# A change to a kernel

A Trainium2 kernel in Tile. Each change is traced through the code before it is run; then its result is given, and at the end why.

## The inputs

From the reference program:

~~~python
D_MODEL = 1024
BATCH = 1
SEQ = 1024
DEPTH = 1
GRID_W = 64
CTX_LEN = 256
MLSTM_HEADS = 4
MLSTM_DH = 128
MLSTM_W = MLSTM_HEADS * MLSTM_DH
MLSTM_CHUNK = 64
QK_CONV = 3
N_GATES = 4 * MLSTM_HEADS
ATTN_HEADS = 8
KV_HEADS = 2
ATTN_DH = 64
ATTN_W = ATTN_HEADS * ATTN_DH
KV_W = KV_HEADS * ATTN_DH
GQA_GROUP = ATTN_HEADS // KV_HEADS
WINDOW = 128
ATTN_BLOCK = 128
ROPE_BASE = 10000.0
ROPE_AXIS_PAIRS = ATTN_DH // 4
MIX_W = MLSTM_W + ATTN_W
IN_SPLITS = (2 * MLSTM_W, 3 * MLSTM_W, 4 * MLSTM_W, 4 * MLSTM_W + N_GATES,
             4 * MLSTM_W + N_GATES + ATTN_W, 4 * MLSTM_W + N_GATES + ATTN_W + KV_W)
IN_COLS = 4 * MLSTM_W + N_GATES + ATTN_W + 2 * KV_W
D_FF = 2816
FFN_CONV = 3
EPS = 1e-6
kernel_name = 'hymba_mlstm_swa_convglu_dit'
_drawn_inputs = setup_inputs
def setup_inputs(seed: int = 0) -> dict:
    key = jax.random.key(seed)
    ks = jax.random.split(key, 20)
    nrm = lambda k, shape, s: jax.random.normal(k, shape, jnp.float32) * s
    f_bias = jnp.linspace(3.0, 6.0, MLSTM_HEADS, dtype=jnp.float32)
    zero_h = jnp.zeros((MLSTM_HEADS,), jnp.float32)
    gate_base = jnp.stack([zero_h, f_bias, zero_h, f_bias]).reshape(-1)
    return {
        'x': nrm(ks[0], (BATCH, SEQ, D_MODEL), 1.0),
        'c': nrm(ks[1], (BATCH, D_MODEL), 1.0),
        'ctx': nrm(ks[2], (BATCH, CTX_LEN, D_MODEL), 1.0),
        'c_ctx': nrm(ks[3], (D_MODEL,), 1.0),
        'w_ada': nrm(ks[4], (DEPTH, D_MODEL, 6 * D_MODEL), 0.5 * D_MODEL ** -0.5),
        'b_ada': nrm(ks[5], (DEPTH, 6 * D_MODEL), 0.02),
        'norm_mix': 1.0 + nrm(ks[6], (DEPTH, D_MODEL), 0.02),
        'norm_ffn': 1.0 + nrm(ks[7], (DEPTH, D_MODEL), 0.02),
        'w_in': nrm(ks[8], (DEPTH, D_MODEL, IN_COLS), D_MODEL ** -0.5),
        'gate_b': gate_base[None, :] + nrm(ks[9], (DEPTH, N_GATES), 0.1),
        'qk_conv_w': nrm(ks[10], (DEPTH, QK_CONV, 2 * MLSTM_W), QK_CONV ** -0.5),
        'qk_conv_b': nrm(ks[11], (DEPTH, 2 * MLSTM_W), 0.02),
        'mlstm_norm': 1.0 + nrm(ks[12], (DEPTH, MLSTM_W), 0.02),
        'attn_sink': nrm(ks[13], (DEPTH, ATTN_HEADS), 0.5),
        'w_out': nrm(ks[14], (DEPTH, MIX_W, D_MODEL), MIX_W ** -0.5),
        'w_up': nrm(ks[15], (DEPTH, D_MODEL, 2 * D_FF), D_MODEL ** -0.5),
        'ffn_conv_w': nrm(ks[16], (DEPTH, FFN_CONV, D_FF), FFN_CONV ** -0.5),
        'ffn_conv_b': nrm(ks[17], (DEPTH, D_FF), 0.02),
        'w_down': nrm(ks[18], (DEPTH, D_FF, D_MODEL), D_FF ** -0.5),
        'final_norm': 1.0 + nrm(ks[19], (D_MODEL,), 0.02),
    }
def setup_inputs(seed=0):
    import zlib
    import numpy as np
    out = dict(_drawn_inputs(seed))
    spreads = {}
    factors = {'ctx': 3.172,
     'norm_mix': 8.0,
     'norm_ffn': 8.0,
     'qk_conv_b': 173.944,
     'mlstm_norm': 32.398,
     'attn_sink': 8.0,
     'ffn_conv_b': 23.414,
     'final_norm': 22.655}
    for name, (base, spread) in spreads.items():
        noise = np.random.default_rng([zlib.crc32(name.encode()), seed]).standard_normal(out[name].shape)
        drawn = base * np.exp(spread * noise) if base else spread * noise
        out[name] = jnp.asarray(drawn.astype(out[name].dtype))
    for name, factor in factors.items():
        out[name] = (out[name] * factor).astype(out[name].dtype)
    return out
~~~

## The kernel

This version passes the check below. Parts that the changes do not touch are left out, as marked.

~~~python
from contextlib import ExitStack
import numpy as np
import concourse.bass as bass
import concourse.tile as tile
from concourse import mybir
F32 = mybir.dt.float32
F32R = mybir.dt.float32r
BF16 = mybir.dt.bfloat16
AF = mybir.ActivationFunctionType
ALU = mybir.AluOpType
AX = mybir.AxisListType
PSUM = bass.MemoryType.PSUM
DRAM = bass.MemoryType.DRAM
P = 128
D = 1024
KT = D // P
SEQ = 1024
CTX = 256
NL = SEQ // P
NC = CTX // P
NCH = NL + NC
H = 4
DH = 128
AH = 8
KVH = 2
ADH = 64
FF = 2816
NF = FF // P
EPS = 1e-6
BIG = 1e30
XW = 272
PB = 6
RATE = 1.4
RATE3 = 0.37
QB = 2
GC = (-1, 1, 3, 5)
NA = 1
LAG = 2
LW3 = 12
FN = 7
TN = 5
SA = 2
LW = 5
WBS = (4, 4, 5, 6)
HB = 4
XB = 4
CUT = 4
MV = ((1, 3), (3,), (1, 3))
SP = {}
# ... lines 50 to 52 left out
    SP[_n] = (_o, _o + _w)
    _o += _w
NSP = _o
RW = {}
# ... lines 57 to 60 left out
NRW = _o
def build(tc, I, out, dbg=None):
    nc = tc.nc
    dbg = dbg or {}
    V, S, G, T = nc.vector, nc.scalar, nc.gpsimd, nc.tensor
    top = ExitStack()
    cp = top.enter_context(tc.tile_pool(name="cp", bufs=1))
    ident = cp.tile([P, P], F32, name="ident")
    identr = cp.tile([P, P], F32R, name="identr")
    identb = cp.tile([P, P], BF16, name="identb")
    ones = cp.tile([P, P], F32, name="ones")
    amask = cp.tile([P, 2, P], BF16, name="amask")
    nsink = cp.tile([P, AH], F32, name="nsink")
    sp = cp.tile([P, NSP], F32, name="sp")
    ada2 = cp.tile([P, 32], F32, name="ada2")
    scc = cp.tile([P, KT], F32, name="scc")
    eps_t = cp.tile([P, 1], F32, name="eps_t")
    cp.tile([P, 24], F32, name="pad")
    def spc(n, i=0, w=1):
        a = SP[n][0] + i
        return sp[:, a:a + w]
    def rwc(n, i=0, w=None):
        a, b = RW[n]
        return rw[:, a + i:(b if w is None else a + i + w)]
    nc.sync.dma_start(sp[:], I["sp"])
    nc.sync.dma_start(ident[:], I["cst"][:, 0])
    def dump(name, ap):
        if name in dbg:
            nc.sync.dma_start(dbg[name], ap)
    kvp = top.enter_context(tc.tile_pool(name="kvp", bufs=1, space=DRAM))
    kv_d = kvp.tile([NCH, P, 2 * P], F32, name="kv_d")
    q_d = kvp.tile([NL, P, AH, P], F32, name="q_d")
    row_d = kvp.tile([32, P], F32, name="row_d")
    x2_d = [kvp.tile([P, D], F32, name=f"x2_d{b}") for b in range(NL)]
    act_d = [kvp.tile([P, SEQ], F32, name=f"act_d{m}") for m in range(NF)]
    rstk = ExitStack()
    rp = rstk.enter_context(tc.tile_pool(name="rp", bufs=1, side="right"))
    ym = rp.tile([P, NL, 512], F32, name="ym")
    p1 = ExitStack()
    hps = [p1.enter_context(tc.tile_pool(name=f"hp{n}", bufs=1)) for n in range(2)]
    hl_ = lambda n: [hps[n].tile([P, KT, 512], F32R, name=f"hl{n}{i}", tag=f"hl{n}{i}") for i in range(2)]
    hl = [hl_(0)]
    cstk = ExitStack()
    sr = cstk.enter_context(tc.tile_pool(name="sr", bufs=2, side="right"))
    hcp = cstk.enter_context(tc.tile_pool(name="hcp", bufs=1, side="right"))
    hc = [hcp.tile([P, KT, CTX], F32R, name=f"hc{i}") for i in range(2)]
    def hsl(part, kt, c):
        if c < NC:
            return hc[part][:, kt, c * P:(c + 1) * P]
        c -= NC
        return hl[c // 4][part][:, kt, c % 4 * P:(c % 4 + 1) * P]
    st = p1.enter_context(tc.tile_pool(name="st", bufs=2))
    def load_split(src, w, rawf=None):
        hi, lo = (st.tile([P, KT, XW], F32R, name=n, tag=n)[:].rearrange("p a b -> p (a b)")[:, :KT * w]
                  .rearrange("p (k f) -> p k f", k=KT) for n in ("wh", "wl"))
        for q in range(2):
            ks = slice(4 * q, 4 * q + 4)
            raw = rawf() if rawf else sr.tile([P, 4, XW], F32, name="wr", tag="wr")
            nc.sync.dma_start(raw[:, :, :w], src[:, ks, :])
            S.copy(hi[:, ks, :w], raw[:, :, :w])
            V.tensor_tensor(out=lo[:, ks, :w], in0=raw[:, :, :w], in1=hi[:, ks, :w].bitcast(F32), op=ALU.subtract)
        return hi, lo
    pdk, pkk, plk, pa_ = (ExitStack() for _ in range(4))
    pd = pdk.enter_context(tc.tile_pool(name="pd", bufs=2, space=PSUM, side="right"))
    pk = pkk.enter_context(tc.tile_pool(name="pk", bufs=1, space=PSUM))
    pl = plk.enter_context(tc.tile_pool(name="pl", bufs=4, space=PSUM))
    xp = p1.enter_context(tc.tile_pool(name="xp", bufs=2))
    gates = xp.tile([P, NCH, 16], F32, name="gates", bufs=1)
    tri = xp.tile([P, 2, P], F32, name="tri", bufs=1)
    bigr = xp.tile([P, 2, P], F32R, name="bigr", bufs=1)
    rw = xp.tile([P, 536], F32, name="rw", bufs=1)
    rope = xp.tile([P, 2, NL, ADH], F32, name="rope", bufs=1)
    p0 = ExitStack()
    xt = p0.enter_context(tc.tile_pool(name="xt", bufs=1))
    xin = p0.enter_context(tc.tile_pool(name="xin", bufs=XB))
    xT = xt.tile([P, KT, NCH * P], F32, name="xT")
    ssum = xt.tile([P, NCH], F32, name="ssum")
    rstd = xt.tile([P, NCH], F32, name="rstd")
    sc = xt.tile([P, 2 * KT], F32, name="sc")
    arow = ym[:, 1]
    scp = ym[:, 2, 0:32 * KT].rearrange("p (k j) -> p k j", k=KT)
    sel = xt.tile([P, 2], F32, name="sel")
    modG = xt.tile([P, KT, 2], F32, name="modG")
    modS = xt.tile([P, KT, 2], F32, name="modS")
# ... lines 145 to 153 left out
    def x_load(c):
        xis[c] = xin.tile([P, D], F32, name="xi", tag="xi")
        src = I["ctx"][c * P:(c + 1) * P, :] if c < NC else I["x"][(c - NC) * P:(c - NC + 1) * P, :]
        nc.sync.dma_start(xis[c][:], src)
    def x_norm(c):
        xi = xis[c]
        S.activation(ym[:, 0].bitcast(BF16), xi[:], AF.Square, accum_out=ssum[:, c:c + 1])
        S.activation(rstd[:, c:c + 1], ssum[:, c:c + 1], AF.Sqrt, bias=eps_t[:], scale=1.0 / D)
        V.reciprocal(rstd[:, c:c + 1], rstd[:, c:c + 1])
        V.tensor_scalar(out=xi[:], in0=xi[:], scalar1=rstd[:, c:c + 1], scalar2=None, op0=ALU.mult)
    def x_trans(c):
        xi = xis.pop(c)
        for q in range(2):
            pts[c, q] = pl.tile([P, 4, P], F32, name="pt", tag="l")
            for k in range(4):
                kt = 4 * q + k
                T.transpose(pts[c, q][:, k, :], xi[:, kt * P:(kt + 1) * P], ident[:])
    def x_evac(c):
        for q, e in enumerate((S.copy, V.tensor_copy)):
            e(xT[:, 4 * q:4 * q + 4, c * P:(c + 1) * P], pts.pop((c, q))[:])
    def bc(ap, n):
        return ap.unsqueeze(2).broadcast_to([ap.shape[0], ap.shape[1], n])
    pas = {}
    def ada_piece(n, q, cut=1):
        if q == 0:
            pas[n] = pd.tile([P, 512], F32, name="pa", tag="d")
        pa = pas[n]
        if n == 1:
            wt = st.tile([P, KT, XW], F32R, name="wt", tag=("wh", "wl")[q])
            wa = wt[:].rearrange("p a b -> p (a b)")[:, 0:2048].bitcast(F32).rearrange("p (k f) -> p k f", k=4)
        else:
            if q == 0:
                was[n] = hps[1].tile([P, KT, 512], F32, name="wa", tag=("hl10", "hl11")[n == 2])
            wa = was[n][:, 4 * q:4 * q + 4]
        w = 4 // cut
        for i in range(cut):
            r0 = 512 * q + P * w * i
            nc.sync.dma_start(
                wa[:, w * i:w * i + w], I["w_ada"][r0:r0 + P * w, 512 * n:512 * n + 512].rearrange("(k p) f -> p k f", p=P))
        for k in range(4):
            T.matmul(pa[32 * k:32 * k + 32], scp[:, 4 * q + k], wa[:, k, :], start=q == 0, stop=q == 1)
        if q == 1:
            S.copy(arow, pa[:])
    was = {}
    def ada_vec(n):
        pm = pl.tile([P, 512], F32, name="pm", tag="l")
        for j in range(4):
            T.matmul(pm[:, 2 * j:2 * j + 2], arow[:, j * P:(j + 1) * P], sel[:], start=True, stop=True)
        half, dst = n % 2, (modS, modG)[n // 2]
        k4 = slice(4 * half, 4 * half + 4)
        V.tensor_tensor(out=dst[:, k4], in0=pm[:, 0:8].rearrange("p (j c) -> p j c", j=4),
                        in1=bc(spc(("bsh_a", "bsc_a")[n // 2], 4 * half, 4), 2), op=ALU.add)
        if n >= 2:
            V.scalar_tensor_tensor(out=dst[:, k4], in0=dst[:, k4], scalar=1.0, in1=bc(spc("nmix", 4 * half, 4), 2),
                                   op0=ALU.add, op1=ALU.mult)
    def modulate(half, grp):
        t0, w, j, dst = ((0, 256, 1, hc), (256, 512, 0, hl[0]), (768, 512, 0, hl[-1]))[grp]
        hhs = {}
        kts = [kt for kt in range(4 * half, 4 * half + 4)]
        kts.sort(key=lambda kt: kt % 4 not in MV[grp])
        for kt in kts:
            hhs[kt] = xin.tile([P, 512], F32, name="hh", tag="hh", bufs=HB)[:, :w]
            eng = V if kt % 4 in MV[grp] else G
            eng.tensor_scalar(out=hhs[kt], in0=xT[:, kt, t0:t0 + w], scalar1=modG[:, kt, j:j + 1],
                              scalar2=modS[:, kt, j:j + 1], op0=ALU.mult, op1=ALU.add)
        for kt in kts:
            S.copy(dst[0][:, kt, 0:w], hhs[kt])
            V.tensor_tensor(out=dst[1][:, kt, 0:w], in0=hhs[kt],
                            in1=dst[0][:, kt, 0:w].bitcast(F32), op=ALU.subtract)
    def mm3(ps, st_hi, st_lo, mv_hi, mv_lo, first, last):
        T.matmul(ps, st_hi, mv_hi, start=first, stop=False)
        T.matmul(ps, st_hi, mv_lo, start=False, stop=False)
        T.matmul(ps, st_lo, mv_hi, start=False, stop=last)
    pxs = {}
    def px_mm(c, kts):
        if kts[0] == 0:
            pxs[c] = pd.tile([P, 512], F32, name="px", tag="d")
        px = pxs[c]
        for kt in kts:
            mm3(px[:, :XW], hsl(0, kt, c), hsl(1, kt, c), wX[0][:, kt, :], wX[1][:, kt, :], kt == 0, kt == KT - 1)
    def px_out(c):
        px = pxs.pop(c)
        V.tensor_tensor(out=gates[:, c, :], in0=px[:, 0:16], in1=rwc("gate_b"), op=ALU.add)
        kv = xp.tile([P, 2 * P], F32, name="kv", tag="kv", bufs=3)
        if c < NC:
            S.copy(kv[:], px[:, 16:XW])
        else:
            S.copy(kv[:, P:], px[:, 16 + P:XW])
            kr = xp.tile([P, P], F32, name="kr", tag="kr")
            S.copy(kr[:], px[:, 16:16 + P])
            ta = xp.tile([P, 2, P], F32, name="ta", tag="ta", bufs=1)
            for i in range(2):
                G.tensor_tensor(out=ta[:, i].rearrange("p (h e) -> p h e", h=KVH),
                                in0=kr[:].rearrange("p (h e) -> p h e", h=KVH),
                                in1=rope[:, i, c - NC].unsqueeze(1).broadcast_to([P, KVH, ADH]), op=ALU.mult)
            tv = ta[:].rearrange("p i (a s j) -> p i a s j", s=2, j=16)
            kvv = kv[:, :P].rearrange("p (a s j) -> p a s j", s=2, j=16)
            G.tensor_tensor(out=kvv[:, :, 0], in0=tv[:, 0, :, 0], in1=tv[:, 1, :, 1], op=ALU.subtract)
            G.tensor_tensor(out=kvv[:, :, 1], in0=tv[:, 1, :, 0], in1=tv[:, 0, :, 1], op=ALU.add)
        nc.sync.dma_start(kv_d[c], kv[:])
    K0, K1 = range(4), range(4, 8)
    with tc.manual_schedule(engines={mybir.EngineType.PE, mybir.EngineType.DVE, mybir.EngineType.Activation, mybir.EngineType.Pool}):
        ada_piece(0, 0, cut=CUT)
        x_load(0); x_norm(0)
        ada_piece(0, 1)
        x_load(1); x_trans(0); x_norm(1); x_evac(0)
        ada_piece(2, 0)
        ada_vec(0)
        x_load(2); x_trans(1); x_norm(2); x_evac(1)
        ada_piece(2, 1)
        x_load(3); x_trans(2); x_norm(3); x_evac(2)
        ada_piece(1, 0)
        ada_vec(2)
        modulate(0, 0)
        x_load(4); x_trans(3); x_norm(4); x_evac(3)
        wX = load_split(I["w_x"], XW)
        ada_piece(1, 1)
        x_load(5); x_trans(4); x_norm(5); x_evac(4)
        ada_piece(3, 0)
        ada_vec(1)
        x_trans(5); x_evac(5)
        modulate(0, 1)
        ada_piece(3, 1)
        ada_vec(3)
        x_load(6); x_norm(6)
        nc.sync.dma_start(rw[:], I["rw"][0:1, 0:536].broadcast_to([P, 536]))
        px_mm(0, K0)
        px_mm(1, K0)
        modulate(1, 0)
        x_trans(6); x_evac(6)
        x_load(7); x_norm(7)
        hl.append(hl_(1))
        px_mm(0, K1); px_out(0)
        modulate(1, 1)
        px_mm(1, K1); px_out(1)
        x_trans(7); x_evac(7)
        nc.sync.dma_start(tri[:], I["cst"][:, 1:3])
        x_load(8); x_norm(8)
        nc.sync.dma_start(rope[:], I["rope"])
        px_mm(2, range(8)); px_out(2)
        x_trans(8); x_evac(8)
        x_load(9); x_norm(9)
        px_mm(3, range(8)); px_out(3)
        x_trans(9); x_evac(9)
        modulate(0, 2)
        wkq = load_split(I["w_h"][0, 0], 256)
        px_mm(4, range(8)); px_out(4)
        modulate(1, 2)
        px_mm(5, range(8)); px_out(5)
        bigf = xin.tile([P, D], F32, name="bigf", tag="xi")[:].rearrange("p (a b c) -> p a b c", a=4, b=2)
        nc.sync.dma_start(bigf[:, 0], I["cst"][:, 3:5])
# ... lines 305 to 311 left out
        for c in range(6, NCH):
            px_mm(c, range(8)); px_out(c)
    p0.close()
    mstk = ExitStack()
    gp = mstk.enter_context(tc.tile_pool(name="gp", bufs=1))
    qk = mstk.enter_context(tc.tile_pool(name="qk", bufs=2))
    tp = mstk.enter_context(tc.tile_pool(name="tp", bufs=2))
    astk = ExitStack()
    ap2 = astk.enter_context(tc.tile_pool(name="ap2", bufs=2))
    def g80(name, dt=F32):
        return gp.tile([P, 2, NCH, H], dt, name=name)
# ... lines 323 to 326 left out
    rr = gp.tile([40, 2, P], F32, name="rr")
    cm = gp.tile([40, 2, P], F32, name="cm")
    dg = gp.tile([40, 2, 40], F32, name="dg")
# ... lines 330 to 332 left out
    M_ = lf
# ... lines 334 to 336 left out
    def gate_chain():
# ... lines 338 to 353 left out
        pg = pl.tile([P, 512], F32, name="pg", tag="l")
# ... lines 355 to 361 left out
        pr = pl.tile([P, 512], F32, name="pr", tag="l")
# ... lines 363 to 370 left out
        pc = pl.tile([P, 512], F32, name="pc", tag="l")
# ... lines 372 to 396 left out
    def conv(dst, ps, w, cb):
        S.activation(dst, ps[:, :w], AF.Identity, bias=spc("qkc", cb + 3), scale=spc("qkc", cb + 1))
        V.scalar_tensor_tensor(out=dst[:, 1:w], in0=ps[:, 0:w - 1], scalar=spc("qkc", cb), in1=dst[:, 1:w],
                               op0=ALU.mult, op1=ALU.add)
        V.scalar_tensor_tensor(out=dst[:, 0:w - 1], in0=ps[:, 1:w], scalar=spc("qkc", cb + 2), in1=dst[:, 0:w - 1],
                               op0=ALU.mult, op1=ALU.add)
    def silu(dst, ps, w):
        S.activation(ps[:, :w], dst, AF.Tanh)
        V.scalar_tensor_tensor(out=dst, in0=ps[:, :w], scalar=1.0, in1=dst, op0=ALU.add, op1=ALU.mult)
    marks = []
    def heads():
        return (qk.tile([P, NCH * P], F32, name="kT", tag="kT"), qk.tile([P, SEQ], F32, name="qT", tag="qT"),
                qk.tile([P, NCH, DH + 1], F32, name="va", tag="va"))
    def dense(h, wkq, wvo, kT, qT, va):
        def kq(which):
            pp = pk.tile([P, SEQ], F32, name="pp", tag="pp")
            pc_ = pd.tile([P, 512], F32, name="pc_", tag="d") if which == 0 else None
# ... lines 414 to 435 left out
        def vo(b):
            pv = pd.tile([P, 512], F32, name="pv", tag="d")
            for kt in range(KT):
                mm3(pv[:, :256], hsl(0, kt, NC + b), hsl(1, kt, NC + b), wvo[0][0][:, kt, :256], wvo[0][1][:, kt, :256],
                    kt == 0, kt == KT - 1)
                if kt % 2:
                    yield 0.64
            S.copy(va[:, NC + b, 0:DH], pv[:, 0:DH])
            marks.append(V.tensor_copy(ym[:, b, h * DH:(h + 1) * DH], pv[:, DH:2 * DH]).ins)
            while later:
                silu(*later.pop())
# ... lines 447 to 450 left out
        pc_ = pd.tile([P, 512], F32, name="pc_", tag="d")
# ... lines 452 to 456 left out
        vct = xp.tile([P, CTX], F32, name="vct", tag="kv", bufs=3)
# ... lines 458 to 461 left out
        pt = pl.tile([P, 512], F32, name="pt", tag="l")
# ... lines 463 to 474 left out
    def mlstm(h, kT, qT, va):
        cbk = tp.tile([P, NL, DH + 1], F32, name="cbk", tag="cbk", bufs=1)
        kwf = tp.tile([P, NCH - 1, DH], F32, name="kwf", tag="kwf", bufs=1)
        hid = tp.tile([P, NL, DH], F32, name="hid", tag="hid", bufs=1)
        hss = tp.tile([P, NL], F32, name="hss", tag="hss")
# ... lines 480 to 483 left out
        def tr(c):
            pn = pl.tile([P, 512], F32, name="pn", tag="l")
            T.transpose(pn[:, 0:P], kT[:, c * P:(c + 1) * P], ident[:])
            kwb = None
            if c != NC:
                kwb = tp.tile([P, DH], F32, name="kwb", tag="kwb", bufs=3)
                kins[0] = S.activation(kwb[:], pn[:, 0:P], AF.Copy, scale=g1(gw, 1, c)).ins
            if c < NCH - 1:
                V.tensor_scalar(out=kwf[:, c], in0=pn[:, 0:P], scalar1=g1(gw, 0, c), scalar2=None, op0=ALU.mult)
            return pn, kwb
# ... lines 494 to 498 left out
        for i, c in enumerate(order[1][:-1]):
# ... lines 500 to 505 left out
            if c == 1:
                nx = tp.tile([P, E1], F32, name="cst", tag="cst")[:]
# ... lines 508 to 528 left out
        def step(c, ps):
            T.matmul(ps, kwf[:, c], va[:, c], start=True, stop=True)
            nx = tp.tile([P, E1], F32, name="cst", tag="cst")
            if cf[0] is None:
                V.tensor_copy(nx[:], ps)
            else:
                V.scalar_tensor_tensor(out=nx[:], in0=cf[0], scalar=g1(gd, 0, c), in1=ps, op0=ALU.mult, op1=ALU.add)
            cf[0] = nx[:]
        def first(c):
            b = c - NC
            dm = tp.tile([P, 4, P], F32R, name="dm", tag="dm")
# ... lines 540 to 542 left out
            pe = pl.tile([P, 512], F32, name="pe", tag="l")
# ... lines 544 to 548 left out
            ee = tp.tile([P, 2, P], F32, name="ee", tag="ee")
# ... lines 550 to 554 left out
        def second(c, ee):
            b = c - NC
            qs = qT[:, b * P:(b + 1) * P]
            pj = pl.tile([P, 512], F32, name="pj", tag="l")
            pi = pl.tile([P, 512], F32, name="pi", tag="l")
# ... lines 560 to 565 left out
            nm = tp.tile([P, 2, E1], F32, name="nm", tag="nm")
# ... lines 567 to 569 left out
            dn = tp.tile([P, 2], F32, name="dn", tag="dn")
# ... lines 571 to 577 left out
        for c in range(NC):
            pn = pl.tile([P, 512], F32, name="pn", tag="l")
# ... lines 580 to 589 left out
        def finish():
            S.activation(hss[:], hss[:], AF.Sqrt, bias=eps_t[:], scale=1.0 / DH)
            V.reciprocal(hss[:], hss[:])
            for b in range(NL):
                V.scalar_tensor_tensor(out=yv[:, b], in0=hid[:, b], scalar=hss[:, b:b + 1], in1=yv[:, b],
                                       op0=ALU.mult, op1=ALU.mult)
# ... lines 596 to 599 left out
    onesr = gp.tile([P, P], F32R, name="onesr")
    V.tensor_copy(onesr[:], ones[:])
    def ada_second(n):
        acc = ap2.tile([P, 512], F32, name="acc", tag="acc")
        for kt in range(KT):
            w2 = ap2.tile([P, 512], F32, name="w2", tag="w2")
# ... lines 606 to 612 left out
        pq = pl.tile([P, 512], F32, name="pq", tag="l")
# ... lines 614 to 617 left out
    def ada_next():
        if ada_todo:
            g = ada_second(ada_todo.pop(0))
            next(g)
            if ada_prev:
                next(ada_prev.pop())
            ada_prev.append(g)
        elif ada_prev:
            next(ada_prev.pop())
    def row(i):
        return row_d[8 * i:8 * i + 8, :].rearrange("(o a) b -> o (a b)", o=1).broadcast_to([P, D])
    def kprep(c):
        kb = xp.tile([P, KVH, 2, ADH], F32, name="kb", tag="kv", bufs=3)
        for i in range(2):
            nc.sync.dma_start(kb[:, :, i], kv_d[c][:, 0:P].rearrange("p (g e) -> p g e", g=KVH))
        yield
        pt = pO.tile([P, 512], F32, name="po", tag="o") if c % 2 else pU.tile([P, 2 * P], F32, name="u", tag="u")
        for g in range(KVH):
            T.transpose(pt[:, g * P:(g + 1) * P], kb[:, g].rearrange("p a e -> p (a e)"), ident[:])
        pv = pt[:, 0:256].rearrange("p (g s) -> p g s", g=KVH)
        hi, lo = (kT2[i][:, :, c * P:(c + 1) * P] for i in range(2))
        S.copy(hi, pv)
        V.tensor_tensor(out=lo, in0=pv, in1=hi.bitcast(F32), op=ALU.subtract)
    def qproj(i, b):
        px = pd.tile([P, 512], F32, name="px", tag="d")
# ... lines 643 to 647 left out
        if i == 0:
            zs.append(pq.tile([P, 2, 2 * P], F32, name="z", tag="p_", bufs=PB, padded_shape=[P, 2, 320]))
        qt = zs[b][:, i]
        S.activation(qt, px[:, :256], AF.Copy, scale=float(ADH) ** -0.5)
        ta = xp.tile([P, 2 * P], F32, name="ta3", tag="ta", bufs=1)
# ... lines 653 to 660 left out
    def qtrans(i, b):
        qs = pq.tile([P, 4, 2, ADH], F32R, name="qs", tag="qs", bufs=3)
        qh = zs[b][:, i].rearrange("p (h e) -> p h e", h=4)
        S.copy(qs[:, :, 0], qh)
        V.tensor_tensor(out=qs[:, :, 1], in0=qh, in1=qs[:, :, 0].bitcast(F32), op=ALU.subtract)
        yield
        pt = pl.tile([P, 512], F32, name="pt", tag="l")
        for j in range(4):
            T.transpose(pt[:, j * P:(j + 1) * P].bitcast(F32R), qs[:, j].rearrange("p a e -> p (a e)"), identr[:])
        QT = pq.tile([P, 4, P], F32R, name="QTo", tag="QTo", bufs=2)
        S.copy(QT[:], pt[:].rearrange("p (j q) -> p j q", j=4))
        nc.sync.dma_start(q_d[b][:, 4 * i:4 * i + 4, :], QT[:].bitcast(F32))
    def load_wo(kt, eng, pool, tag=None):
        raw = wm.tile([P, D], F32, name="wor", tag="wor", bufs=2)
        nc.sync.dma_start(raw[:], I["w_out"][kt * P:(kt + 1) * P, :])
        eng.tensor_tensor(out=raw[:], in0=raw[:], in1=rga[:], op=ALU.mult)
        hi, lo = (w4(F32R, "wo4") if tag else pool.tile([P, D], F32R, name=f"wo{n}{kt}") for n in "hl")
        S.copy(hi[:], raw[:])
        V.tensor_tensor(out=lo[:], in0=raw[:], in1=hi[:].bitcast(F32), op=ALU.subtract)
        return hi, lo
    def load_vv(k):
        raw = wm.tile([P, D], F32, name="wor", tag="wor", bufs=2)
        rv = raw[:, 0:5 * P].rearrange("p (c e) -> p c e", c=5)
        nc.sync.dma_start(rv, kv_d[5 * k:5 * k + 5, :, P:].rearrange("c p e -> p c e"))
        rv = rv.rearrange("p c (g e) -> p c g e", g=KVH)
        vh, vl = (vv[:, 5 * k:5 * k + 5, :, j * ADH:(j + 1) * ADH] for j in range(2))
        S.copy(vh, rv)
        V.tensor_tensor(out=vl, in0=rv, in1=vh.bitcast(F32), op=ALU.subtract)
    QTs = {}
    def load_q(b):
        QTs[b] = wm.tile([P, AH, P], F32R, name="QT", tag="QT", bufs=2)
        return nc.sync.dma_start(QTs[b][:].bitcast(F32), q_d[b]).ins
    zs, wos, kgens, loads = [], [], [], []
    qpend = []
    def push(g):
        next(g)
        qpend.append(g)
        if len(qpend) > LAG:
            next(qpend.pop(0), 0)
    qseq = [(i, b) for h_ in range(2) for i in range(2) for b in range(4 * h_, 4 * h_ + 4)]
    def qgen():
        for t, (i, b) in enumerate(qseq):
            yield from qproj(i, b)
            if t:
                push(qtrans(*qseq[t - 1]))
            for _ in range(-(-len(kgens) // max(2 * NL - 1 - t, 1))):
                push(kgens.pop(0))
            if loads:
                loads.pop(0)()
            if t == 2 * NL - 2:
                load_q(0)
# ... lines 712 to 726 left out
    for h in range(H):
# ... lines 728 to 730 left out
        else:
            wq = [load_split(I["w_q"][0], 256)]
            late = lambda: wq.append(load_split(I["w_q"][1], 256, lambda: pq.tile([P, 4, 256], F32, name="wr", tag="rga")))
# ... lines 734 to 736 left out
            prw = pl.tile([P, 512], F32, name="prw", tag="l")
            T.transpose(prw[:32, 0:P], ada2[:], ident[:])
            arw = ap2.tile([P, 512], F32, name="arw", tag="w2")
# ... lines 740 to 743 left out
            pq = rstk.enter_context(tc.tile_pool(name="pq", bufs=1, side="right"))
# ... lines 745 to 748 left out
        with tc.manual_schedule(engines={mybir.EngineType.PE}):
            rate = RATE if nh else RATE3
            for n, _ in enumerate(mlstm(h, *cur)):
                if n == (LW if nh else LW3):
                    late()
                    if h == H - 1:
                        rga = pq.tile([P, D], F32, name="rga", tag="rga")
# ... lines 756 to 765 left out
            if nh is None:
                mstk.close()
                plk.close()
                pl = pT = pa_.enter_context(tc.tile_pool(name="pT", bufs=2, space=PSUM))
                pO = pa_.enter_context(tc.tile_pool(name="pO", bufs=1, space=PSUM))
                pU = pa_.enter_context(tc.tile_pool(name="pU", bufs=1, space=PSUM))
                wm = rstk.enter_context(tc.tile_pool(name="wm", bufs=1, side="right"))
                kT2 = [wm.tile([P, KVH, NCH * P], F32R, name=f"kT2{i}") for i in range(2)]
                vv = wm.tile([P, NCH, KVH, P], F32R, name="vv")
# ... lines 775 to 785 left out
    yp = p2.enter_context(tc.tile_pool(name="yp", bufs=1))
    yTa = yp.tile([P, 4, SEQ], F32, name="yTa")
    wop = p2.enter_context(tc.tile_pool(name="wop", bufs=1))
    pb_ = ExitStack()
    t3 = pb_.enter_context(tc.tile_pool(name="t3", bufs=2, reuse_waits="tile"))
    xs = {}
    lastk = ExitStack()
    lw = lastk.enter_context(tc.tile_pool(name="lw", bufs=6))
    w4 = lambda dt, n: lw.tile([P, D], dt, name=n, tag="w4")
    x2t = lambda: lw.tile([P, D], F32, name="x2", tag="x2", bufs=2)
    t2 = pa_.enter_context(tc.tile_pool(name="t2", bufs=2))
    def wout_m(b):
        pt = pT.tile([P, 512], F32, name="pt", tag="l")
# ... lines 799 to 801 left out
        ph = t2.tile([P, 512], F32R, name="ymh", tag="ymh", bufs=1)
        pl_ = t2.tile([P, 512], F32R, name="yml", tag="yml", bufs=1)
# ... lines 804 to 809 left out
        for n in range(2):
            ns = slice(512 * n, 512 * n + 512)
            po = pO.tile([P, 512], F32, name="po", tag="o")
# ... lines 813 to 820 left out
    def wout_f(b):
        bs = slice(b * P, (b + 1) * P)
        yh = t2.tile([P, 4, P], F32R, name="yh", tag="ymh", bufs=1)
        yl = t2.tile([P, 4, P], F32R, name="yl", tag="yml", bufs=1)
        xb = t3.tile([P, D], F32, name="x2", tag="x2")
# ... lines 826 to 831 left out
        for n in range(2):
            ns = slice(512 * n, 512 * n + 512)
            po = pO.tile([P, 512], F32, name="po", tag="o")
# ... lines 835 to 841 left out
    class Pair:
        def __init__(self, b, g, r):
            self.b, self.g, self.r = b, g, r
            self.lb, self.hb = max(b - 1, 0), min(b + 1, NL - 1)
            self.nb = self.hb - self.lb + 1
            self.nk = CTX + self.nb * P
            self.nkb = 2 + self.nb
            self.h0 = 4 * g + 2 * r
            self.nm, self.ss = (t2.tile([P, 2], F32, name=n, tag=n, bufs=4) for n in ("nm2", "ss"))
            self.p, self.sv, self.pt, self.ph, self.pl = [None] * 2, [None] * 2, [None] * 3, [None] * 3, [None] * 3
        def S(self, j):
            b, g, nb = self.b, self.g, self.nb
            QT = QTs[b]
            h = self.h0 + j
            sps = pSs[j][0].tile([P, 1024], F32, name="sps", tag=pSs[j][1])
# ... lines 857 to 867 left out
        def mxo(self, j):
            V.tensor_reduce(out=self.nm[:, j:j + 1], in_=self.sv[j], axis=AX.X, op=ALU.max, negate=True)
            V.tensor_tensor(out=self.nm[:, j:j + 1], in0=self.nm[:, j:j + 1], in1=nsink[:, self.h0 + j:self.h0 + j + 1],
                             op=ALU.min)
        def ex(self, j):
            self.p[j] = pq.tile([P, 640], F32, name="p_", tag="p_", bufs=PB)
            S.activation(self.p[j][:, :self.nk], self.sv[j], AF.Exp, bias=self.nm[:, j:j + 1], scale=1.0,
                         accum_out=self.ss[:, j:j + 1])
        def nrm(self):
            sk = t2.tile([P, 2], F32, name="sk", tag="sk", bufs=4)
            V.tensor_tensor(out=sk[:], in0=self.nm[:], in1=nsink[:, self.h0:self.h0 + 2], op=ALU.subtract)
            S.activation(sk[:], sk[:], AF.Exp)
            V.tensor_tensor(out=self.ss[:], in0=self.ss[:], in1=sk[:], op=ALU.add)
            V.reciprocal(self.ss[:], self.ss[:])
            for j in range(2):
                w = slice(0, self.nk)
                G.tensor_scalar(out=self.p[j][:, w], in0=self.p[j][:, w], scalar1=self.ss[:, j:j + 1],
                                scalar2=1.0, op0=ALU.mult, op1=ALU.mult)
        def kr(self, i):
            return range(2 * i, min(2 * i + 2, self.nkb))
        def tr(self, i):
            if not self.kr(i):
                return
            self.pt[i] = pT.tile([P, 512], F32, name="pt", tag="l")
            for kk, kb in enumerate(self.kr(i)):
                for j in range(2):
                    T.transpose(self.pt[i][:, (2 * kk + j) * P:(2 * kk + j + 1) * P], self.p[j][:, kb * P:(kb + 1) * P],
                                ident[:])
        def hi(self, i):
            w = len(self.kr(i)) * 2 * P
            if w:
                self.ph[i] = pq.tile([P, 512], F32R, name="ph", tag="qs", bufs=3)
                S.copy(self.ph[i][:, :w], self.pt[i][:, :w])
        def lo(self, i):
            w = len(self.kr(i)) * 2 * P
            if w:
                self.pl[i] = pq.tile([P, 512], F32R, name="pl_", tag="QTo", bufs=2)
                V.tensor_tensor(out=self.pl[i][:, :w], in0=self.pt[i][:, :w], in1=self.ph[i][:, :w].bitcast(F32),
                                op=ALU.subtract)
        def pv(self, i):
            if i == 0:
                self.u = pU.tile([P, 2 * P], F32, name="u", tag="u")
            last = self.nkb - 1
            for m, part in enumerate((self.ph, self.pl)):
                for kk, kb in enumerate(self.kr(i)):
                    c = kb if kb < NC else self.lb + kb
                    T.matmul(self.u[:], vv[:, c, self.g], part[i][:, kk * 2 * P:(kk + 1) * 2 * P],
                             start=kb + m == 0, stop=kb == last and m == 1)
        def y1(self):
            self.ut = t2.tile([P, P], F32, name="ut", tag="ut", bufs=2)
            S.copy(self.ut[0:64], self.u[64:128, 0:P])
            S.copy(self.ut[64:128], self.u[0:64, P:2 * P])
        def y2(self):
            u, ut = self.u, self.ut
            yf = yTa[:, 2 * self.g + self.r, self.b * P:(self.b + 1) * P]
            V.tensor_tensor(out=yf[0:64], in0=u[0:64, 0:P], in1=ut[0:64], op=ALU.add)
            V.tensor_tensor(out=yf[64:128], in0=u[64:128, P:2 * P], in1=ut[64:128], op=ALU.add)
# ... lines 925 to 932 left out
    pSs = [(pk, "pp"), (pa_.enter_context(tc.tile_pool(name="pS", bufs=1, space=PSUM, side="right")), "s")]
    pairs = [(b, g, r) for b in range(NL) for g in range(KVH) for r in range(2)]
    live = {}
# ... lines 936 to 938 left out
    for t in range(len(pairs) + 2):
# ... lines 940 to 947 left out
        def slot(k=1.0):
            global_debt[0] += rate * k
            while fill and global_debt[0] >= 1.0:
                global_debt[0] -= 1.0
                try:
                    next(fill[0])
                except StopIteration:
                    fill.pop(0)
# ... lines 956 to 959 left out
        A = live.get(t, null)
        B = live.get(t - 1, null)
        C = live.get(t - 2, null)
# ... lines 963 to 1000 left out
    eW = top.enter_context(tc.tile_pool(name="eW", bufs=1, side="right", reuse_waits="tile"))
    hbp = rst2.enter_context(tc.tile_pool(name="hbp", bufs=1, side="right", reuse_waits="tile"))
    hB = [hbp.tile([P, 7, 4, 512], F32R, name=f"hB{i}") for i in range(2)]
    tbk = ExitStack()
    tbp = tbk.enter_context(tc.tile_pool(name="tbp", bufs=1, side="right", reuse_waits="tile"))
    B11, B21, B22, T1, T2, T3, T4 = range(7)
    def split2(hi, lo, src):
        S.copy(hi, src)
        V.tensor_tensor(out=lo, in0=src, in1=hi.bitcast(F32), op=ALU.subtract)
    er = eW.tile([P, 2, 512], F32, name="er")
    e0 = [eW.tile([P, 2, 512], F32R, name=f"e0{n}") for n in "hl"]
# ... lines 1012 to 1015 left out
    pA = pu.enter_context(tc.tile_pool(name="pA", bufs=2, space=PSUM, reuse_waits="tile"))
    pTk = ExitStack()
    pT = pTk.enter_context(tc.tile_pool(name="pT2", bufs=4, space=PSUM, reuse_waits="tile"))
    pOk = ExitStack()
    pO = pOk.enter_context(tc.tile_pool(name="pO2", bufs=2, space=PSUM, reuse_waits="tile"))
    ys, hns, rs, pts, raws, tbs = ({} for _ in range(6))
    sub = lambda e, o, x, y: e.tensor_tensor(out=o, in0=x, in1=y, op=ALU.subtract)
    yslice = lambda b: yTa[:, :, b * P:(b + 1) * P]
    def ysplit_h(b, eng=G):
        ys[b] = [t3.tile([P, 4, P], F32R, name=f"y{n}", tag=f"y{n}", bufs=3 if n == "h" else 2) for n in "hl"]
        eng.copy(ys[b][0][:], yslice(b)) if eng is S else eng.tensor_copy(ys[b][0][:], yslice(b))
    def ysplit_l(b):
        sub(V, ys[b][1][:], yslice(b), ys[b][0][:].bitcast(F32))
    def load_x(b):
        xs[b] = t3.tile([P, D], F32, name="x2", tag="x2")[:]
        nc.sync.dma_start(xs[b], x2_d[b][:])
    def wout_n(b, n):
        ns = slice(512 * n, 512 * n + 512)
        po = pO.tile([P, 512], F32, name="po", tag="o")
        yh, yl = ys[b]
        for kt in range(4):
            mm3(po[:], yh[:, kt], yl[:, kt], wos[4 + kt][0][:, ns], wos[4 + kt][1][:, ns], kt == 0, kt == 3)
        return lambda: V.tensor_tensor(out=xs[b][:, ns], in0=po[:], in1=xs[b][:, ns], op=ALU.add)
    def sq(b, n):
        if n == 0:
            hns[b] = t3.tile([P, D], F32, name="hn", tag="hn")
            rs[b] = t3.tile([P, 3], F32, name="r2", tag="r2")
        ns = slice(512 * n, 512 * n + 512)
        S.activation(hns[b][:, ns], xs[b][:, ns], AF.Square, accum_out=rs[b][:, n:n + 1])
        if n == 1:
            V.tensor_scalar(out=rs[b][:, 2:3], in0=rs[b][:, 0:1], scalar1=1.0 / D, scalar2=EPS, op0=ALU.mult, op1=ALU.add)
            S.activation(rs[b][:, 0:1], rs[b][:, 1:2], AF.Sqrt, bias=rs[b][:, 2:3], scale=1.0 / D)
    def norm_b(b, halves=False):
        V.reciprocal(rs[b][:, 0:1], rs[b][:, 0:1])
        if halves:
            S.activation(hns[b][:, 0:512], xs[b][:, 0:512], AF.Copy, scale=rs[b][:, 0:1])
            V.tensor_scalar(out=hns[b][:, 512:D], in0=xs[b][:, 512:D], scalar1=rs[b][:, 0:1], scalar2=None, op0=ALU.mult)
        else:
            S.activation(hns[b][:], xs[b], AF.Copy, scale=rs[b][:, 0:1])
    def trans(b):
        w = 2 if b == 4 else 4
        pts[b] = [pT.tile([P, 4, P], F32, name="pt", tag="t") for _ in range(KT // w)]
        if b == 4:
            pts[b] = pts[b][2:] + pts[b][:2]
        for kt in (4, 5, 6, 7, 0, 1, 2, 3) if b == 4 else range(KT):
            T.transpose(pts[b][kt // w][:, kt % w], hns[b][:, kt * P:(kt + 1) * P], ident[:])
    def evac(b):
        w = KT // len(pts[b])
        raws[b] = (tbp.tile([P, 2, 4, P], F32, name="raw00") if b == 0 else
                   er[:].rearrange("p a (k t) -> p a k t", k=4) if b == 4 else
                   tbp.tile([P, 2, 4, P], F32, name="raw", tag=f"raw{b // 4}", bufs=2 - b // 4))
        for kt in (4, 5, 6, 7, 0, 1, 2, 3) if b == 4 else range(KT):
            ga, sh = ada2[:, 16 + kt:17 + kt], ada2[:, 8 + kt:9 + kt]
            o, i_ = raws[b][:, kt // 4, kt % 4], pts[b][kt // w][:, kt % w]
            if kt // w % 2 == 0:
                S.activation(o, i_, AF.Identity, bias=sh, scale=ga)
            else:
                V.tensor_scalar(out=o, in0=i_, scalar1=ga, scalar2=sh, op0=ALU.mult, op1=ALU.add)
    def split(eng, b, blk, w, src, defer=False):
        ts = slice(b % 4 * P, b % 4 * P + P)
        hi, lo = (hB[i][:, blk:blk + w, :, ts] for i in range(2))
        (V.tensor_copy if defer else S.copy)(hi, src)
        rest = lambda: sub(eng, lo, src, hi.bitcast(F32))
        return rest if defer else rest()
    def sum1(b):
        sub(V, raws[b - 4][:, 0], raws[b][:, 0], raws[b - 4][:, 0])
    def sum2(b):
        tbs[b] = tbp.tile([P, 1, 4, P], F32, name="tb", tag="tb", bufs=2)
        sub(V, tbs[b][:, 0], raws[b][:, 1], raws[b - 4][:, 0])
    def sum34(b):
        sub(G, raws[b][:, 0], raws[b][:, 1], raws[b][:, 0])
        sub(G, raws[b - 4][:, 1], raws[b - 4][:, 1], tbs[b][:, 0])
    split_t1 = lambda b: split(V, b, T1, 1, raws[b - 4][:, 0:1])
    split_t2 = lambda b: split(V, b, T2, 1, tbs[b][:])
    def split34(b):
        split(V, b, T3, 1, raws[b][:, 0:1])
        split(V, b, T4, 1, raws[b - 4][:, 1:2])
    def prod(ps, wt, j, blk, first, last, kts=range(4)):
        for kt in kts:
            ks = slice(kt * P, kt * P + P)
            for (sw, part) in ((0, 0), (0, 1), (1, 0)):
                T.matmul(ps[:], wt[sw][:, j, ks], hB[part][:, blk, kt, :], start=first and kt == 0 and sw + part == 0,
                         stop=last and kt == 3 and sw == 1, skip_group_check=not first)
# ... lines 1099 to 1114 left out
        pp = order[i - 2] if i > 1 else 0 if i == 1 else None
# ... lines 1116 to 1126 left out
        lo = split(V if b == last else G, pp, B11, 2, raws[pp][:], True) if pp is not None and pp < 4 else None
# ... lines 1128 to 1149 left out
    ps_a = pA.tile([P, 512], F32, name="pa", tag="a")
# ... lines 1151 to 1159 left out
    a0p = top.enter_context(tc.tile_pool(name="a0p", bufs=1, reuse_waits="tile"))
    ar0 = a0p.tile([P, 512], F32, name="ar0")
    a0 = [a0p.tile([P, 512], F32R, name=f"a0{n}") for n in "hl"]
    f = ExitStack()
    fr = f.enter_context(tc.tile_pool(name="fr", bufs=1, reuse_waits="tile"))
    fw = f.enter_context(tc.tile_pool(name="fw", bufs=5, reuse_waits="tile"))
    add = lambda e, o, x, y: e.tensor_tensor(out=o, in0=x, in1=y, op=ALU.add)
    def load_R(m):
        R = fr.tile([P, 7, 512], F32, name="R", tag="R")
        nc.sync.dma_start(R[:, 0:4], I["w_up"][m].rearrange("p q k f -> p q (k f)"))
        return R
    def wsplit(R, i, w, eng=V):
        wt = [fw.tile([P, w, 512], F32R, name=f"w{n}{w}", tag=f"w{n}{w}", bufs=5 if w == 2 else 2) for n in "hl"]
        S.copy(wt[0][:], R[:, i:i + w])
        sub(eng, wt[1][:], R[:, i:i + w], wt[0][:].bitcast(F32))
        return wt
    def load_up(m):
        R = load_R(m)
        add(V, R[:, 4], R[:, 3], R[:, 2])
        sub(V, R[:, 5], R[:, 4], R[:, 0])
        sub(G, R[:, 3], R[:, 0], R[:, 3])
        sub(G, R[:, 6], R[:, 1], R[:, 5])
        return [wsplit(R, 0, 2), wsplit(R, 4, 2), wsplit(R, 2, 2), wsplit(R, 6, 1)]
    R = load_R(0)
# ... lines 1184 to 1186 left out
    ps_a2 = pA.tile([P, 512], F32, name="pa2", tag="a")
# ... lines 1188 to 1203 left out
    pB = pu.enter_context(tc.tile_pool(name="pB", bufs=6, space=PSUM, reuse_waits="tile"))
    newp = lambda pool, n, t: pool.tile([P, 512], F32, name=n, tag=t)
# ... lines 1206 to 1219 left out
    fs = f.enter_context(tc.tile_pool(name="fs", bufs=2, reuse_waits="tile"))
    def upm(m, W):
        w = lambda i: spc("ffc", 4 * m + i)
        h1, h2_ = slice(0, 512), slice(512, 1024)
        u2 = fs.tile([P, 512], F32, name="u2", tag="u2")
        u3 = fs.tile([P, 512], F32, name="u3", tag="u3", bufs=1)
        av = fs.tile([P, SEQ], F32, name="av", tag="av", bufs=1)
        vt = fs.tile([P, 512], F32, name="vt", tag="vt", bufs=1)
        tt = fs.tile([P, SEQ], F32, name="tt", tag="tt")
        if m == 0:
            a, (c_, b_, f_, e_, d_) = ar0, (ps0[n] for n in "cbfed")
            u2b = fs.tile([P, 512], F32, name="u2b", tag="u2")
# ... lines 1232 to 1238 left out
        else:
            sn = fs.tile([P, 512], F32, name="sn", tag="sn")
# ... lines 1241 to 1264 left out
        return nc.sync.dma_start(act_d[m][:], tt[:]).ins
    def fetch(m, half, raw, wd, ar, ac):
        nc.sync.dma_start(raw, I["w_down"][m * P:(m + 1) * P, :])
        split2(wd[0], wd[1], raw)
        got = nc.sync.dma_start(ar[:], act_d[m][:, 512 * half:512 * half + 512]).ins
        split2(ac[0][:], ac[1][:], ar[:])
        return wd, ac, got
    W = None
    for m in range(NF):
        nW = load_up(m + 1) if m + 1 < NF else None
        stored = upm(m, W)
        W = nW
# ... lines 1277 to 1281 left out
    gr = g.enter_context(tc.tile_pool(name="gr", bufs=4, reuse_waits="tile"))
    gw = g.enter_context(tc.tile_pool(name="gw", bufs=8, reuse_waits="tile"))
    go = g.enter_context(tc.tile_pool(name="go", bufs=2, reuse_waits="tile"))
    gfr = go.tile([P, D], F32, name="gfr", bufs=1)
    fnr = go.tile([P, D], F32, name="fnr", bufs=1)
    def load_dn(m, half):
        if m + half == 0:
            return first
        raw = gr.tile([P, D], F32, name="dr", tag="dr")
        wd = [gw.tile([P, D], F32R, name=f"d{n}", tag=f"d{n}") for n in "hl"]
        ar = gr.tile([P, 512], F32, name="ar", tag="ar")
        ac = [gw.tile([P, 512], F32R, name=f"a{n}", tag=f"a{n}") for n in "hl"]
        return fetch(m, half, raw[:], [w[:] for w in wd], ar, ac)
    HEAD, TAIL = 4, 5
    def finale(b, acc, last):
        with tc.issue_after(begun[8]):
            xb = go.tile([P, D], F32, name="x2", tag="x2")
            nc.sync.dma_start(xb[:], x2_d[b][:])
        jk = go.tile([P, D], F32, name="jk2", tag="jk2", bufs=1)
        r2 = go.tile([P, 3], F32, name="r2", tag="r2")
        o = go.tile([P, D], F32, name="o", tag="o")
# ... lines 1303 to 1326 left out
    for half in range(2):
        accs, wds = {}, {}
        def load(m):
            if m not in wds:
                wds[m] = load_dn(m, half)
                if half == 0 and m:
                    begun[m] = wds[m][2]
        def mm(b, m, cols=(0, 1)):
            load(m)
            wd, ac = wds[m][:2]
            if b not in accs:
                accs[b] = [(pA if 2 * b + n >= 6 else pB).tile([P, 512], F32, name="pd_", tag="a" if 2 * b + n >= 6 else "b")
                           for n in range(2)]
            js = slice(b * P, b * P + P)
            for n in cols:
                ns = slice(512 * n, 512 * n + 512)
                mm3(accs[b][n][:], ac[0][:, js], ac[1][:, js], wd[0][:, ns], wd[1][:, ns], m == 0, m == NF - 1)
# ... lines 1344 to 1393 left out
    def put(n, a):
        sp[:, SP[n][0]:SP[n][1]] = a
# ... lines 1396 to 1425 left out
def kernel(**inputs):
# ... lines 1427 to 1431 left out
    for n, a in packed.items():
        a = np.ascontiguousarray(a)
        arrays[f"in_{n}_dram"] = a
        aps[n] = nc.dram_tensor(f"in_{n}_dram", a.shape, mybir.dt.from_np(a.dtype), kind="ExternalInput").ap()
    o = nc.dram_tensor("out_0_dram", (SEQ, D), F32, kind="ExternalOutput").ap()
# ... lines 1437 to 1441 left out
~~~

## The check

Each version is built for the chip and then run in the instruction-level simulator with its race detector on. The run must end, and the outputs must be finite and agree with the reference within bounds. A version can fail by a data race, a semaphore race, a deadlock, NaN or inf, wrong values, a read of memory that it has not written, or a refusal by the build. The simulator fills memory that was never written with NaN and refuses most reads of bytes that still belong to an earlier tile. Tile gives a tile its slot at its first write; tiles of one tag take their slots in the order in which the code first writes them, while other ready work may be reordered; a deadlock over slots is found when the kernel is built.

## Change 1, to the kernel above

~~~diff
--- before.py
+++ after.py
@@ -110,16 +110,29 @@
         c -= NC
         return hl[c // 4][part][:, kt, c % 4 * P:(c % 4 + 1) * P]
     st = p1.enter_context(tc.tile_pool(name="st", bufs=2))
-    def load_split(src, w, rawf=None):
+    def load_split(src, w, rawf=None, split=True):
         hi, lo = (st.tile([P, KT, XW], F32R, name=n, tag=n)[:].rearrange("p a b -> p (a b)")[:, :KT * w]
                   .rearrange("p (k f) -> p k f", k=KT) for n in ("wh", "wl"))
-        for q in range(2):
-            ks = slice(4 * q, 4 * q + 4)
-            raw = rawf() if rawf else sr.tile([P, 4, XW], F32, name="wr", tag="wr")
-            nc.sync.dma_start(raw[:, :, :w], src[:, ks, :])
+        raws = {}
+        def load(q):
+            raws[q] = rawf() if rawf else sr.tile([P, 4, XW], F32, name="wr", tag="wr")
+            nc.sync.dma_start(raws[q][:, :, :w], src[:, 4 * q:4 * q + 4, :])
+        def cut(q):
+            ks, raw = slice(4 * q, 4 * q + 4), raws[q]
             S.copy(hi[:, ks, :w], raw[:, :, :w])
             V.tensor_tensor(out=lo[:, ks, :w], in0=raw[:, :, :w], in1=hi[:, ks, :w].bitcast(F32), op=ALU.subtract)
-        return hi, lo
+        if split:
+            for q in range(2):
+                load(q)
+                cut(q)
+            return hi, lo
+        for q in range(2):
+            load(q)
+        def rest():
+            for q in range(2):
+                cut(q)
+            return hi, lo
+        return rest
     pdk, pkk, plk, pa_ = (ExitStack() for _ in range(4))
     pd = pdk.enter_context(tc.tile_pool(name="pd", bufs=2, space=PSUM, side="right"))
     pk = pkk.enter_context(tc.tile_pool(name="pk", bufs=1, space=PSUM))
@@ -174,10 +187,7 @@
     def bc(ap, n):
         return ap.unsqueeze(2).broadcast_to([ap.shape[0], ap.shape[1], n])
     pas = {}
-    def ada_piece(n, q, cut=1):
-        if q == 0:
-            pas[n] = pd.tile([P, 512], F32, name="pa", tag="d")
-        pa = pas[n]
+    def ada_load(n, q, cut=1):
         if n == 1:
             wt = st.tile([P, KT, XW], F32R, name="wt", tag=("wh", "wl")[q])
             wa = wt[:].rearrange("p a b -> p (a b)")[:, 0:2048].bitcast(F32).rearrange("p (k f) -> p k f", k=4)
@@ -190,11 +200,18 @@
             r0 = 512 * q + P * w * i
             nc.sync.dma_start(
                 wa[:, w * i:w * i + w], I["w_ada"][r0:r0 + P * w, 512 * n:512 * n + 512].rearrange("(k p) f -> p k f", p=P))
+        wps[n, q] = wa
+    def ada_mm(n, q):
+        if q == 0:
+            if n in (0, 1):
+                pas[-1] = pk.tile([P, SEQ], F32, name="pa", tag="pp")
+            pas[n] = pas[-1][:, 512 * (n // 2):512 * (n // 2) + 512]
+        pa, wa = pas[n], wps.pop((n, q))
         for k in range(4):
             T.matmul(pa[32 * k:32 * k + 32], scp[:, 4 * q + k], wa[:, k, :], start=q == 0, stop=q == 1)
         if q == 1:
-            S.copy(arow, pa[:])
-    was = {}
+            S.copy(arow, pa)
+    was, wps = {}, {}
     def ada_vec(n):
         pm = pl.tile([P, 512], F32, name="pm", tag="l")
         for j in range(4):
@@ -252,51 +269,56 @@
             G.tensor_tensor(out=kvv[:, :, 1], in0=tv[:, 1, :, 0], in1=tv[:, 0, :, 1], op=ALU.add)
         nc.sync.dma_start(kv_d[c], kv[:])
     K0, K1 = range(4), range(4, 8)
-    with tc.manual_schedule(engines={mybir.EngineType.PE, mybir.EngineType.DVE, mybir.EngineType.Activation, mybir.EngineType.Pool}):
-        ada_piece(0, 0, cut=CUT)
-        x_load(0); x_norm(0)
-        ada_piece(0, 1)
-        x_load(1); x_trans(0); x_norm(1); x_evac(0)
-        ada_piece(2, 0)
-        ada_vec(0)
-        x_load(2); x_trans(1); x_norm(2); x_evac(1)
-        ada_piece(2, 1)
-        x_load(3); x_trans(2); x_norm(3); x_evac(2)
-        ada_piece(1, 0)
-        ada_vec(2)
+    with tc.manual_schedule(engines={mybir.EngineType.PE, mybir.EngineType.DVE, mybir.EngineType.Activation,
+                                     mybir.EngineType.Pool, mybir.EngineType.SP}):
+        ada_load(0, 0, CUT); x_load(0)
+        ada_load(0, 1); x_load(1)
+        ada_load(2, 0); x_load(2)
+        ada_load(2, 1); x_load(3)
+        ada_load(1, 0)
+        ada_mm(0, 0); x_norm(0)
+        ada_mm(0, 1); x_trans(0); x_norm(1); x_evac(0)
+        x_load(4)
+        ada_mm(2, 0); ada_vec(0); x_trans(1); x_norm(2); x_evac(1)
+        wX = load_split(I["w_x"], XW, split=False)
+        x_load(5); ada_load(1, 1)
+        ada_mm(2, 1); x_trans(2); ada_vec(2); x_norm(3); x_evac(2)
+        ada_load(3, 0); ada_load(3, 1)
         modulate(0, 0)
-        x_load(4); x_trans(3); x_norm(4); x_evac(3)
-        wX = load_split(I["w_x"], XW)
-        ada_piece(1, 1)
-        x_load(5); x_trans(4); x_norm(5); x_evac(4)
-        ada_piece(3, 0)
-        ada_vec(1)
+        wX = wX()
+        ada_mm(1, 0); x_trans(3); x_norm(4); x_evac(3)
+        x_load(6)
+        px_mm(0, K0)
+        ada_mm(1, 1); x_trans(4); x_norm(5); x_evac(4)
+        nc.sync.dma_start(rw[:], I["rw"][0:1, 0:536].broadcast_to([P, 536]))
+        x_load(7)
+        ada_mm(3, 0); ada_vec(1)
+        px_mm(1, K0)
         x_trans(5); x_evac(5)
         modulate(0, 1)
-        ada_piece(3, 1)
-        ada_vec(3)
-        x_load(6); x_norm(6)
-        nc.sync.dma_start(rw[:], I["rw"][0:1, 0:536].broadcast_to([P, 536]))
-        px_mm(0, K0)
-        px_mm(1, K0)
+        ada_mm(3, 1); ada_vec(3)
+        hl.append(hl_(1))
         modulate(1, 0)
+        x_norm(6)
+        x_load(8)
         x_trans(6); x_evac(6)
-        x_load(7); x_norm(7)
-        hl.append(hl_(1))
+        x_norm(7)
         px_mm(0, K1); px_out(0)
         modulate(1, 1)
         px_mm(1, K1); px_out(1)
         x_trans(7); x_evac(7)
+        x_load(9)
+        x_norm(8)
         nc.sync.dma_start(tri[:], I["cst"][:, 1:3])
-        x_load(8); x_norm(8)
         nc.sync.dma_start(rope[:], I["rope"])
+        wkq = load_split(I["w_h"][0, 0], 256, split=False)
         px_mm(2, range(8)); px_out(2)
         x_trans(8); x_evac(8)
-        x_load(9); x_norm(9)
+        x_norm(9)
         px_mm(3, range(8)); px_out(3)
         x_trans(9); x_evac(9)
         modulate(0, 2)
-        wkq = load_split(I["w_h"][0, 0], 256)
+        wkq = wkq()
         px_mm(4, range(8)); px_out(4)
         modulate(1, 2)
         px_mm(5, range(8)); px_out(5)
~~~

### Trace

1. The hunks in order.
- `load_split` gains `split=False`: both `wh`/`wl` tiles of pool `st` (bufs=2) are created at the call, both raw loads go to tag `wr` of `sr` (bufs=2), and the writes of `hi`, `lo` move into `rest()`.
- `ada_piece` splits into `ada_load` (DMA, tags `wh`, `wl`, `hl10`, `hl11`) and `ada_mm`.
- `ada_mm` takes its accumulator from `pk`, tag `pp`, [P, 1024] F32, instead of `pd`, tag `d`.
- The schedule block adds SP to `manual_schedule` and reorders many of its calls.

2. PSUM space. `pd` has 2 banks and `pl` has 4. `pp` is 4 KiB, 2 banks, the same shape that `kq` gives this tag. The total is 8. n=0 and n=1 use columns 0:512, n=2 and n=3 use 512:1024, one bank each. `S.copy(arow, pa)` reads a PSUM slice on ScalarE, which is legal.

3. Accumulation. Each matmul writes `pa[32 * k:32 * k + 32]` with `start=q == 0`. The Trainium skill, "PSUM — Partial Sum Buffer", states that a first matmul clears bits only in its own bank and the quadrants it writes, so the four groups k=0..3 are independent. `px_mm(0, K0)` runs between `ada_mm(1, 0)` and `ada_mm(1, 1)` but writes a `pd` bank, so the open group is untouched.

4. The `pp` slot (bufs=1). `ada_mm` order: (0,0), (0,1), (2,0), (2,1), (1,0), (1,1), (3,0), (3,1). Tile A serves n=0 and n=2; its last access is the copy in `ada_mm(2, 1)`. Tile B is first written by `ada_mm(1, 0)`, later in the code. `pas[-1]` is tile A at (2,0) and tile B at (3,0), as needed.

5. `arow` readers. Copy 0, `ada_vec(0)`, copy 2, `ada_vec(2)`, copy 1, `ada_vec(1)`, copy 3, `ada_vec(3)`: each vector is read before the next copy. `modulate(0, 0)` needs halves from n=0 and n=2, both done. `modulate(1, 0)` needs n=1 and n=3 and follows `ada_vec(3)`. `modulate(0, 1)` reads `xT` columns 256:768, chunks 2 to 5, after `x_evac(5)`. `modulate(0, 2)` follows `x_evac(9)`.

6. Tag `wh`, two slots. First writes in code order: `wt(1,0)` by DMA, `wX` hi in `wX()`, `wkq` hi in `wkq()`. `wkq` hi needs `wt(1,0)` free, and its last reader is `ada_mm(1, 0)`, long before. Tag `wl`: `wX` lo is created first, but `wt(1,1)` is written first, by `ada_load(1, 1)`. Slots are given at first write, so the order is `wt(1,1)`, `wX` lo, `wkq` lo. `ada_mm(1, 1)` frees the slot for `wkq` lo. Never more than two are live.

7. Tag `wr`, two slots. Both `wX` raws load at once and fill both slots. `cut(0)` and `cut(1)` in `wX = wX()` free them. The `wkq` loads stand later on SP, after `x_load(9)`. The cuts wait for their DMAs and for earlier ACT/DVE work, which step 9 follows.

8. Tags `hl10`, `hl11` (bufs=1). `was[0]` takes `hl10` and `was[2]` takes `hl11`. `was[3]` takes `hl10` again at `ada_load(3, 0)`, after `ada_mm(0, 1)`, the last reader of `was[0]`. The `hl[1]` tiles are first written in `modulate(0, 2)`, after `ada_mm(3, 1)`.

9. SP now keeps code order. Could a DMA that waits for a slot hold back a load that the release needs? The SP order is: a00, x0, a01, x1, a20, x2, a21, x3, a10, x4, wX0, wX1, x5, a11, a30, a31, x6, rw, x7, x8, kv0, kv1, x9, tri, rope, wkq0, wkq1, kv2, and so on. Tag `xi` has XB=4 slots.
- x4 needs `x_trans(0)`, and x5 needs `x_trans(1)`. PE work before those uses a00, a01, a20, all earlier on SP.
- x6 needs `x_trans(2)`, which follows `ada_mm(2, 1)` and uses a21.
- x7 needs `x_trans(3)`, which follows `ada_mm(1, 0)` and uses a10.
- x8 needs `x_trans(4)`. Before it PE runs `px_mm(0, K0)`, which needs the wX cuts and `modulate(0, 0)`, and `ada_mm(1, 1)`, which needs a11. All these loads precede x8.
- x9 needs `x_trans(5)`, which is already behind kv0 and kv1.
- kv0 needs `px_out(0)`: `rw`, `modulate(1, 0)`, and on ACT/DVE `x_norm(6)`, `x_norm(7)`. x6, x7 and rw precede it on SP.
- `bigf` is the eleventh `xi` tile and needs `x_trans(6)`.
Every release is traced before the instruction that waits for it, so no edge points forward in code order.

10. Tag `l`, four banks. Order: pt0 (2), pm0, pt1 (2), pt2 (2), pm2, pt3, pt4, pm1, pt5, pm3. The fifth tile, pt1 q=1, needs pt0 q=0, freed by `x_evac(0)`. pt2 takes the slots of pt0 q=1 and pm0. pm2 is written while pt2 is still live, and takes the slot of pt1 q=0, freed by `x_evac(1)`. At most three are live at once.

11. Tag `d`, two banks. px0 opens at `px_mm(0, K0)`, px1 at `px_mm(1, K0)`. Both stay open across `ada_mm(3, 1)`. An accumulator in `pd` would have needed a third slot there; the move to `pk` removes that need. px2 follows `px_out(0)`.

12. Moved reads. `px_mm(0, K0)` reads `hc` kt 0..3 from `modulate(0, 0)` and `wX[0]`, `wX[1]`, now a tuple after `wX = wX()`. `px_mm(0, K1)` follows `modulate(1, 0)`. `px_mm(2, range(8))` needs `modulate(0, 1)` and `modulate(1, 1)`, both earlier. `rw` is loaded before `px_out(0)`, and `rope` before `px_out(2)`, its first reader since c=2 is not below NC. `wkq` is a tuple before any use. Each `x_norm(c)` follows `x_load(c)` and precedes `x_trans(c)` for c=0..9.

13. `wkq` raws are written as `[:, :, :256]` and read with the same slice in `cut`; `hi` is viewed as k=8 by 256, and q=0,1 cover kt 0..7.

14. Tag `hh`, four slots: each `modulate` writes four tiles and frees them in its second loop, traced before the next call.

15. Left out: lines 145 to 153 (writers of `scp`, `sel`), 305 to 311 and most of `dense`.

16. Weighing. No read precedes its write, no tag exceeds its slots, and PSUM stays at 8 banks. The riskiest new access is `ada_load(1, 1)` taking a `wl` slot while `wX` lo is created but unwritten, together with in-order SP. It closes because only two `wl` tiles are live until `ada_mm(1, 1)`, which precedes `wkq = wkq()`. A slot deadlock is the residual risk. The forecast is a pass.

Verdict before the run: it passes the check (chance of passing: 77 in 100).

### Result

The version passed the check.

## Why change 1 passed

A near version deadlocked:

~~~text
DeadlockException: Deadlock detected!
Tile px_379 (needed by I-380, InstMatmult from kernel.py::239) is waiting for a slot of tag 'd' of pool 'pd' (bufs=2); all of that tag's slots are held by pa_368, px_331.
If the tiles on a line above must be live at the same time, raise bufs= for their tag or give some of them another tag.
  line 1457, in kernel: with tile.TileContext(nc) as tc:
~~~

From that version to this one:

~~~diff
--- before.py
+++ after.py
@@ -204,10 +204,12 @@
     def ada_mm(n, q):
         if q == 0:
-            pas[n] = pd.tile([P, 512], F32, name="pa", tag="d")
+            if n in (0, 1):
+                pas[-1] = pk.tile([P, SEQ], F32, name="pa", tag="pp")
+            pas[n] = pas[-1][:, 512 * (n // 2):512 * (n // 2) + 512]
         pa, wa = pas[n], wps.pop((n, q))
         for k in range(4):
             T.matmul(pa[32 * k:32 * k + 32], scp[:, 4 * q + k], wa[:, k, :], start=q == 0, stop=q == 1)
         if q == 1:
-            S.copy(arow, pa[:])
+            S.copy(arow, pa)
     was, wps = {}, {}
     def ada_vec(n):
~~~

The change moves `px_mm(0, K0)` and `px_mm(1, K0)` up among the ada matmuls, and each `px` stays open until `px_out`, which follows `modulate(1, 0)` and so `ada_mm(3, 1)`. Tag `d` of `pd` has two slots. The line that keeps this right is `pas[-1] = pk.tile([P, SEQ], F32, name="pa", tag="pp")`, which takes the accumulators out of tag `d`.

The near version kept `pas[n] = pd.tile([P, 512], F32, name="pa", tag="d")`. The message says `px_379` waits for a slot of `d`, held by `pa_368` and `px_331`. By code order these are likely chunk 1's `px`, the accumulator of `ada_mm(3, 0)` and chunk 0's `px`. That accumulator is freed by the copy in `ada_mm(3, 1)`, and `px_331` by `px_out(0)`. Both need matmuls that the manual PE order puts behind `px_mm(1, K0)`. The rule comes from the message: three tiles live at once cannot share `bufs=2`. The build stops, so no program results.

In the passing version one two-bank `pp` tile holds n=0 and n=2, and the next holds n=1 and n=3, first written after the copy in `ada_mm(2, 1)`. PSUM stays at 2 + 2 + 4 = 8 banks. The original kernel was safe because both `px_mm` calls followed `ada_piece(3, 1)`. A chip run of this version: not run.

The trace in hindsight. Step 11 decided it: two `px` tiles stay open across `ada_mm(3, 1)`, and the move to `pk` spares a third slot of `d`. Step 4 closed the new `pp` slot.

Step 10 holds: in code order three tiles of tag `l` are live when `ada_vec(2)` writes pm2 beside the two pt2 tiles, pm1 is written only after `x_evac(4)`, and four is reached nowhere in the printed block. One clause of step 9 is wrong if "behind" is read as later: `x_trans(5)` stands before `px_out(0)` and `px_out(1)`, and it is the load x9 that stands behind kv0 and kv1 on SP. The step's conclusion holds.

Step 9 rested on the assumption that SP keeps code order under `manual_schedule`; step 15 named the left-out writers of `scp` and `sel`. The pass settles, for the build and the simulator, the slot-deadlock doubt of step 16 over `wl` and the SP order.

To carry over. When a reordering under `manual_schedule` leaves PSUM accumulations open across other matmul groups, count the tiles of each tag that are live at each first write against `bufs`, and check that the instruction that frees a slot, and the matmuls it needs, are traced before the instruction that waits for it.
